# A change to a kernel

A Trainium2 kernel in Tile. Each change is traced through the code before it is run; then its result is given, and at the end why.

## The inputs

From the reference program:

~~~python
D_MODEL = 2048
BATCH = 1
SEQ = 1024
DEPTH = 1
N_MIXERS = 2
EPS = 1e-6
CONV_WIDTH = 3
CONV_DIM = D_MODEL
GLA_HEADS = 4
GLA_KEY_DIM = D_MODEL // 2
GLA_VAL_DIM = D_MODEL
GLA_HEAD_K = GLA_KEY_DIM // GLA_HEADS
GLA_HEAD_V = GLA_VAL_DIM // GLA_HEADS
GLA_GATE_RANK = 16
GATE_LOGIT_NORMALIZER = 16.0
GLA_CHUNK = 64
GLA_IN_DIM = 2 * GLA_KEY_DIM + 2 * GLA_VAL_DIM + GLA_GATE_RANK
kernel_name = "hybrid_shortconv_gla_interleaved"
_drawn_inputs = setup_inputs
def setup_inputs(seed: int = 0) -> dict:
    key = jax.random.key(seed)
    ks = jax.random.split(key, 16)
    nrm = lambda k, shape, s: jax.random.normal(k, shape, jnp.float32) * s
    return {
        "x": nrm(ks[0], (BATCH, SEQ, D_MODEL), 1.0),
        "norm0_w": 1.0 + nrm(ks[1], (D_MODEL,), 0.02),
        "conv0_w_in": nrm(ks[2], (D_MODEL, 4 * CONV_DIM), D_MODEL ** -0.5),
        "conv0_w_conv": nrm(ks[3], (CONV_DIM, CONV_WIDTH), CONV_WIDTH ** -0.5),
        "conv0_w_out": nrm(ks[4], (CONV_DIM, D_MODEL), CONV_DIM ** -0.5),
        "norm1_w": 1.0 + nrm(ks[5], (D_MODEL,), 0.02),
        "gla1_w_in": nrm(ks[6], (D_MODEL, GLA_IN_DIM), D_MODEL ** -0.5),
        "gla1_w_gk2": nrm(ks[7], (GLA_GATE_RANK, GLA_KEY_DIM), GLA_GATE_RANK ** -0.5),
        "gla1_b_gk2": nrm(ks[8], (GLA_KEY_DIM,), 0.01),
        "gla1_gn_w": 1.0 + nrm(ks[9], (GLA_HEAD_V,), 0.02),
        "gla1_w_out": nrm(ks[10], (GLA_VAL_DIM, D_MODEL), GLA_VAL_DIM ** -0.5),
        "norm_f_w": 1.0 + nrm(ks[11], (D_MODEL,), 0.02),
    }
def setup_inputs(seed=0):
    import zlib
    import numpy as np
    out = dict(_drawn_inputs(seed))
    spreads = {}
    factors = {}
    for name, (base, spread) in spreads.items():
        noise = np.random.default_rng([zlib.crc32(name.encode()), seed]).standard_normal(out[name].shape)
        drawn = base * np.exp(spread * noise) if base else spread * noise
        out[name] = __import__('jax').numpy.asarray(drawn.astype(out[name].dtype))
    for name, factor in factors.items():
        out[name] = (out[name] * factor).astype(out[name].dtype)
    return out
~~~

## The kernel

This version passes the check below.

~~~python
from contextlib import ExitStack
import concourse.bass as bass
import concourse.tile as tile
from concourse import mybir
from concourse._compat import with_exitstack
F32 = mybir.dt.float32
F32R = mybir.dt.float32r
AF = mybir.ActivationFunctionType
ALU = mybir.AluOpType
P = 128
T = 1024
D = 2048
NK = D // P
NB = 512
EPS = 1e-6
KB1 = 4
KB2 = 2
LOOKAHEAD = 2
@with_exitstack
def hybrid_kernel(
    ctx: ExitStack,
    tc: tile.TileContext,
    x: bass.AP,
    x_t: bass.AP,
    norm0_w: bass.AP,
    w_in: bass.AP,
    w_conv: bass.AP,
    w_out: bass.AP,
    norm_f_w: bass.AP,
    out: bass.AP,
):
    nc = tc.nc
    const = ctx.enter_context(tc.tile_pool(name="const", bufs=1))
    big = ctx.enter_context(tc.tile_pool(name="big", bufs=NK))
    raws = ctx.enter_context(tc.tile_pool(name="raws", bufs=3))
    whs = ctx.enter_context(tc.tile_pool(name="whs", bufs=3))
    wls = ctx.enter_context(tc.tile_pool(name="wls", bufs=3))
    psum = ctx.enter_context(tc.tile_pool(name="psum", bufs=2, space=bass.MemoryType.PSUM))
    dram = ctx.enter_context(tc.tile_pool(name="dram", bufs=1, space=bass.MemoryType.DRAM))
    n0 = const.tile([P, NK], F32, name="n0")
    wc = const.tile([P, NK, 3], F32, name="wc")
    nc.scalar.dma_start(n0, norm0_w)
    nc.scalar.dma_start(wc, w_conv)
    rstd_dram = dram.tile([T], F32, name="rstd_dram")
    y_dram = [dram.tile([P, T], F32, name=f"y_dram{c}", tag=f"y_dram{c}") for c in range(NK - 1)]
    def split_weights(raw, kb, name):
        wh = whs.tile([P, 1024], F32R, name=f"wh_{name}", tag="wh")
        wl = wls.tile([P, 1024], F32R, name=f"wl_{name}", tag="wl")
        nc.scalar.copy(wh, raw)
        nc.vector.tensor_tensor(wl, raw, wh.bitcast(F32), op=ALU.subtract)
        return wh, wl
    def prep_in(c, pair, kb):
        raw = raws.tile([P, 1024], F32, name=f"wi_{c}_{pair}_{kb}", tag="raw")
        if c == 0 and pair == 0 and kb == 0:
            for ki in range(KB1):
                nc.sync.dma_start(raw[:, ki * 256:(ki + 1) * 256], w_in[c, pair, kb][:, ki * 256:(ki + 1) * 256])
                if ki == 0:
                    load_x(0)
        else:
            nc.sync.dma_start(raw, w_in[c, pair, kb])
        return split_weights(raw, kb, f"{c}_{pair}_{kb}")
    def prep_out(half, j, kb):
        raw = raws.tile([P, 1024], F32, name=f"wo_{half}_{j}_{kb}", tag="raw")
        nc.sync.dma_start(raw, w_out[j, kb])
        return split_weights(raw, kb, f"o{half}_{j}_{kb}")
    preps = [(prep_in, (c, pair, kb)) for c in range(NK) for pair in range(2) for kb in range(NK // KB1)]
    preps += [(prep_out, (half, j, kb)) for half in range(2) for j in range(4) for kb in range(NK // KB2)]
    state = {"next": 0}
    ready = {}
    def prepare(upto):
        while state["next"] < min(upto, len(preps)):
            f, args = preps[state["next"]]
            ready[state["next"]] = f(*args)
            state["next"] += 1
    xs = {}
    def load_x(k):
        xr = raws.tile([P, T], F32, name=f"xr_{k}", tag="raw")
        nc.sync.dma_start(xr, x_t[k * P:(k + 1) * P, :])
        xt = big.tile([P, 2, T], F32R, name=f"xt_{k}", tag="big")
        nc.scalar.activation(xt[:, 0, :], xr, AF.Copy, scale=n0[:, k:k + 1])
        nc.vector.scalar_tensor_tensor(
            xt[:, 1, :], xr, n0[:, k:k + 1], xt[:, 0, :].bitcast(F32), op0=ALU.mult, op1=ALU.subtract
        )
        xs[k] = xt
    chunk = 0
    ys = {}
    with ExitStack() as ph1:
        work = ph1.enter_context(tc.tile_pool(name="work", bufs=1))
        xsq = ph1.enter_context(tc.tile_pool(name="xsq", bufs=2))
        rbc = work.tile([P, T], F32, name="rbc")
        cu = work.tile([P, T + 2], F32, name="cu")
        nc.vector.memset(cu[:, 0:2], 0.0)
        def token_scale():
            ss = const.tile([P, 2, T // P], F32, name="ss")
            xv = x.rearrange("(p j) d -> p j d", j=T // P)
            for j in range(T // P):
                for h in range(2):
                    xt = xsq.tile([P, D // 2], F32, name=f"xsq_{j}_{h}", tag="xsq")
                    nc.gpsimd.dma_start(xt, xv[:, j, h * (D // 2):(h + 1) * (D // 2)])
                    nc.scalar.activation(xt, xt, AF.Square, accum_out=ss[:, h, j:j + 1])
            ms = const.tile([P, T // P], F32, name="ms")
            nc.vector.tensor_tensor(ms, ss[:, 0, :], ss[:, 1, :], op=ALU.add)
            nc.vector.tensor_scalar(ms, ms, 1.0 / D, EPS, op0=ALU.mult, op1=ALU.add)
            pw = const.tile([P, T // P], F32, name="pw")
            nc.vector.memset(pw, -0.5)
            rs = const.tile([P, T // P], F32, name="rs")
            nc.gpsimd.tensor_tensor(rs, ms, pw, op=ALU.pow)
            nc.gpsimd.dma_start(rstd_dram.rearrange("(p j) -> p j", j=T // P), rs)
            nc.gpsimd.dma_start(rbc, rstd_dram.partition_broadcast(P))
        conv = None
        for c in range(NK):
            for pair in range(2):
                ps = psum.tile([P, 4, NB], F32, name=f"ps_{c}_{pair}", tag="ps")
                last = c == NK - 1 and pair == 1
                for kb in range(NK // KB1):
                    prepare(chunk + 1 if chunk == 0 else chunk + 1 + LOOKAHEAD)
                    wh, wl = ready.pop(chunk)
                    for ki in range(KB1):
                        k = kb * KB1 + ki
                        if k not in xs:
                            load_x(k)
                        xt = xs[k]
                        for g in range(2):
                            ws = slice((ki * 2 + g) * P, (ki * 2 + g + 1) * P)
                            for w, xi in ((wh, 0), (wh, 1), (wl, 0)):
                                for h in range(2):
                                    nc.tensor.matmul(
                                        ps[:, g * 2 + h, :],
                                        w[:, ws],
                                        xt[:, xi, h * NB:(h + 1) * NB],
                                        start=(k == 0 and w is wh and xi == 0),
                                        stop=(k == NK - 1 and w is wl),
                                    )
                        if last:
                            if k < NK - 1:
                                yr = raws.tile([P, T], F32, name=f"yr_{k}", tag="raw")
                                nc.gpsimd.dma_start(yr, y_dram[k])
                                yt = big.tile([P, 2, T], F32R, name=f"yt_{k}", tag="big")
                                nc.scalar.copy(yt[:, 0, :], yr)
                                nc.vector.tensor_tensor(yt[:, 1, :], yr, yt[:, 0, :].bitcast(F32), op=ALU.subtract)
                                ys[k] = yt
                    chunk += 1
                if c == 0 and pair == 0:
                    token_scale()
                p0 = ps[:, 0:2, :].rearrange("p h n -> p (h n)")
                p1 = ps[:, 2:4, :].rearrange("p h n -> p (h n)")
                ta = work.tile([P, T], F32, name=f"ta_{c}_{pair}", tag="ta")
                nc.vector.tensor_tensor(ta, p0, rbc, op=ALU.mult)
                if pair == 0:
                    nc.vector.tensor_tensor(cu[:, 2:], p1, rbc, op=ALU.mult)
                    nc.vector.tensor_tensor(cu[:, 2:], cu[:, 2:], ta, op=ALU.mult)
                    conv = work.tile([P, T], F32, name=f"conv_{c}", tag="conv")
                    nc.scalar.activation(conv, cu[:, 0:T], AF.Copy, scale=wc[:, c, 0:1])
                    for i in (1, 2):
                        nc.vector.scalar_tensor_tensor(
                            conv, cu[:, i:i + T], wc[:, c, i:i + 1], conv, op0=ALU.mult, op1=ALU.add
                        )
                else:
                    bg = work.tile([P, T], F32, name=f"bg_{c}", tag="bg")
                    nc.vector.tensor_tensor(bg, p1, rbc, op=ALU.mult)
                    sg = work.tile([P, T], F32, name=f"sg_{c}", tag="sg")
                    nc.scalar.activation(sg, ta, AF.Sigmoid)
                    nc.vector.tensor_tensor(bg, bg, conv, op=ALU.mult)
                    nc.vector.tensor_tensor(ta, ta, sg, op=ALU.mult)
                    nc.vector.tensor_tensor(bg, bg, ta, op=ALU.mult)
                    if c < NK - 1:
                        nc.gpsimd.dma_start(y_dram[c], bg)
                    else:
                        yt = big.tile([P, 2, T], F32R, name=f"yt_{c}", tag="big")
                        nc.scalar.copy(yt[:, 0, :], bg)
                        nc.vector.tensor_tensor(yt[:, 1, :], bg, yt[:, 0, :].bitcast(F32), op=ALU.subtract)
                        ys[c] = yt
    stage = ctx.enter_context(tc.tile_pool(name="stage", bufs=4))
    fin = ctx.enter_context(tc.tile_pool(name="fin", bufs=1))
    wf = fin.tile([P, D], F32, name="wf")
    nc.gpsimd.dma_start(wf, norm_f_w.partition_broadcast(P))
    pw1 = const.tile([P, 1], F32, name="pw1")
    nc.vector.memset(pw1, -0.5)
    for half in range(2):
        st = []
        for t in range(4):
            s = stage.tile([P, D], F32, name=f"st_{half}_{t}", tag="st")
            r0 = (half * 4 + t) * P
            nc.gpsimd.dma_start(s, x[r0:r0 + P, :])
            st.append(s)
        sums = [fin.tile([P, 4], F32, name=f"sums_{half}_{t}") for t in range(4)]
        for j in range(4):
            ps = psum.tile([P, 4, NB], F32, name=f"po_{half}_{j}", tag="ps")
            last = half == 1 and j == 3
            ws = []
            def products(k, t):
                wh, wl = ws[k // KB2]
                cs = slice((k % KB2) * NB, (k % KB2 + 1) * NB)
                r0 = (half * 4 + t) * P
                yt = ys[k]
                for yi, w in ((0, wh), (0, wl), (1, wh)):
                    nc.tensor.matmul(
                        ps[:, t, :],
                        yt[:, yi, r0:r0 + P],
                        w[:, cs],
                        start=(k == 0 and yi == 0 and w is wh),
                        stop=(k == NK - 1 and yi == 1),
                    )
            for kb in range(NK // KB2):
                prepare(chunk + 1 + LOOKAHEAD)
                ws.append(ready.pop(chunk))
                for k in range(kb * KB2, (kb + 1) * KB2):
                    for t in range(4):
                        products(k, t)
                chunk += 1
            for t in range(4):
                cols = slice(j * NB, (j + 1) * NB)
                nc.vector.tensor_tensor(st[t][:, cols], ps[:, t, :], st[t][:, cols], op=ALU.add)
                nc.scalar.activation(ps[:, t, :], st[t][:, cols], AF.Square, accum_out=sums[t][:, j:j + 1])
                if j == 3:
                    tot = fin.tile([P, 1], F32, name=f"tot_{half}_{t}")
                    nc.vector.tensor_reduce(tot, sums[t], axis=mybir.AxisListType.X, op=ALU.add)
                    nc.vector.tensor_scalar(tot, tot, 1.0 / D, EPS, op0=ALU.mult, op1=ALU.add)
                    r = fin.tile([P, 1], F32, name=f"r_{half}_{t}")
                    nc.gpsimd.tensor_tensor(r, tot, pw1, op=ALU.pow)
                    nc.vector.scalar_tensor_tensor(st[t], st[t], r, wf, op0=ALU.mult, op1=ALU.mult)
                    r0 = (half * 4 + t) * P
                    nc.scalar.dma_start(out[r0:r0 + P, :], st[t])
def kernel(**inputs):
    import numpy as np
    import concourse.bacc as bacc
    from concourse.bass_utils import run_bass_kernel_spmd
    x = np.asarray(inputs["x"])
    xf = x.reshape(T, D)
    w_in = np.asarray(inputs["conv0_w_in"]).reshape(NK // KB1, KB1, P, 4, NK, P)[:, :, :, [1, 2, 3, 0]]
    w_in = w_in.reshape(NK // KB1, KB1, P, 2, 2, NK, P).transpose(5, 3, 0, 2, 1, 4, 6)
    w_out = np.asarray(inputs["conv0_w_out"]).reshape(NK // KB2, KB2, P, 4, NB).transpose(3, 0, 2, 1, 4)
    arrays = {
        "x": xf,
        "x_t": xf.T,
        "norm0_w": np.asarray(inputs["norm0_w"]).reshape(NK, P).T,
        "w_in": w_in.reshape(NK, 2, NK // KB1, P, KB1 * 2 * P),
        "w_conv": np.asarray(inputs["conv0_w_conv"]).reshape(NK, P, 3).transpose(1, 0, 2),
        "w_out": w_out.reshape(4, NK // KB2, P, KB2 * NB),
        "norm_f_w": np.asarray(inputs["norm_f_w"]),
    }
    nc = bacc.Bacc("TRN2", target_bir_lowering=False, num_devices=1)
    given, args = {}, []
    for name, a in arrays.items():
        a = np.ascontiguousarray(a)
        given[f"in_{name}_dram"] = a
        args.append(
            nc.dram_tensor(f"in_{name}_dram", a.shape, mybir.dt.from_np(a.dtype), kind="ExternalInput").ap()
        )
    out = nc.dram_tensor("out_0_dram", (T, D), F32, kind="ExternalOutput").ap()
    with tile.TileContext(nc) as tc:
        hybrid_kernel(tc, *args, out)
    r = run_bass_kernel_spmd(nc, [given], core_ids=[0])
    return r.results[0]["out_0_dram"].reshape(x.shape)
~~~

## The check

Each version is built for the chip and then run in the instruction-level simulator with its race detector on. The run must end, and the outputs must be finite and agree with the reference within bounds. A version can fail by a data race, a semaphore race, a deadlock, NaN or inf, wrong values, a read of memory that it has not written, or a refusal by the build. The simulator fills memory that was never written with NaN and refuses most reads of bytes that still belong to an earlier tile. Tile gives a tile its slot at its first write; tiles of one tag take their slots in the order in which the code first writes them, while other ready work may be reordered; a deadlock over slots is found when the kernel is built. The race detector takes semaphore waits and drains, with what follows from them, as order. Queue order serves between TensorE's matmuls and transposes, except in the row-tile case below; on another engine it does not order a compute instruction's write after an earlier compute instruction's read, whatever the distance. It also counts as data races, when nothing orders them, two engines on one PSUM bank and 32-partition quadrant, reads included; two matmuls from different row tiles of one tiling mode into one bank and quadrant; and two Pool instructions in which different Q7 cores both read or both write the same 16 partitions, the cores being counted from each operand's start partition. A wait on an engine's compute instruction covers its earlier compute instructions. Most reads of SBUF or PSUM bytes last written under another tensor's name are refused, padding included.

## Change 1, to the kernel above

~~~diff
--- before.py
+++ after.py
@@ -5,6 +5,7 @@
 from concourse._compat import with_exitstack
 F32 = mybir.dt.float32
 F32R = mybir.dt.float32r
+BF16 = mybir.dt.bfloat16
 AF = mybir.ActivationFunctionType
 ALU = mybir.AluOpType
 P = 128
@@ -16,6 +17,7 @@
 KB1 = 4
 KB2 = 2
 LOOKAHEAD = 2
+WARMUP = 12
 @with_exitstack
 def hybrid_kernel(
     ctx: ExitStack,
@@ -40,7 +42,12 @@
     n0 = const.tile([P, NK], F32, name="n0")
     wc = const.tile([P, NK, 3], F32, name="wc")
     nc.scalar.dma_start(n0, norm0_w)
-    nc.scalar.dma_start(wc, w_conv)
+    nc.gpsimd.dma_start(wc, w_conv)
+    idle = const.tile([P, NB], BF16, name="idle")
+    nc.vector.memset(idle, 0.0)
+    warm = psum.tile([P, 4, NB], F32, name="warm", tag="ps")
+    for _ in range(WARMUP):
+        nc.tensor.matmul(warm[:, 0, :], idle[:, 0:P], idle, start=True, stop=True)
     rstd_dram = dram.tile([T], F32, name="rstd_dram")
     y_dram = [dram.tile([P, T], F32, name=f"y_dram{c}", tag=f"y_dram{c}") for c in range(NK - 1)]
     def split_weights(raw, kb, name):
@@ -52,12 +59,16 @@
     def prep_in(c, pair, kb):
         raw = raws.tile([P, 1024], F32, name=f"wi_{c}_{pair}_{kb}", tag="raw")
         if c == 0 and pair == 0 and kb == 0:
+            wh = whs.tile([P, 1024], F32R, name="wh_0_0_0", tag="wh")
+            wl = wls.tile([P, 1024], F32R, name="wl_0_0_0", tag="wl")
             for ki in range(KB1):
-                nc.sync.dma_start(raw[:, ki * 256:(ki + 1) * 256], w_in[c, pair, kb][:, ki * 256:(ki + 1) * 256])
-                if ki == 0:
-                    load_x(0)
-        else:
-            nc.sync.dma_start(raw, w_in[c, pair, kb])
+                cs = slice(ki * 256, (ki + 1) * 256)
+                nc.sync.dma_start(raw[:, cs], w_in[c, pair, kb][:, cs])
+                nc.scalar.copy(wh[:, cs], raw[:, cs])
+                nc.vector.tensor_tensor(wl[:, cs], raw[:, cs], wh[:, cs].bitcast(F32), op=ALU.subtract)
+                load_x(ki)
+            return wh, wl
+        nc.sync.dma_start(raw, w_in[c, pair, kb])
         return split_weights(raw, kb, f"{c}_{pair}_{kb}")
     def prep_out(half, j, kb):
         raw = raws.tile([P, 1024], F32, name=f"wo_{half}_{j}_{kb}", tag="raw")
@@ -74,19 +85,22 @@
             state["next"] += 1
     xs = {}
     def load_x(k):
-        xr = raws.tile([P, T], F32, name=f"xr_{k}", tag="raw")
-        nc.sync.dma_start(xr, x_t[k * P:(k + 1) * P, :])
+        xr = xstage.tile([P, T], F32, name=f"xr_{k}", tag="xs")
         xt = big.tile([P, 2, T], F32R, name=f"xt_{k}", tag="big")
-        nc.scalar.activation(xt[:, 0, :], xr, AF.Copy, scale=n0[:, k:k + 1])
-        nc.vector.scalar_tensor_tensor(
-            xt[:, 1, :], xr, n0[:, k:k + 1], xt[:, 0, :].bitcast(F32), op0=ALU.mult, op1=ALU.subtract
-        )
+        parts = 2 if k == 0 else 1
+        for i in range(parts):
+            cs = slice(i * (T // parts), (i + 1) * (T // parts))
+            nc.sync.dma_start(xr[:, cs], x_t[k * P:(k + 1) * P, cs])
+            nc.scalar.activation(xt[:, 0, cs], xr[:, cs], AF.Copy, scale=n0[:, k:k + 1])
+            nc.vector.scalar_tensor_tensor(
+                xt[:, 1, cs], xr[:, cs], n0[:, k:k + 1], xt[:, 0, cs].bitcast(F32), op0=ALU.mult, op1=ALU.subtract
+            )
         xs[k] = xt
     chunk = 0
     ys = {}
     with ExitStack() as ph1:
         work = ph1.enter_context(tc.tile_pool(name="work", bufs=1))
-        xsq = ph1.enter_context(tc.tile_pool(name="xsq", bufs=2))
+        xstage = ph1.enter_context(tc.tile_pool(name="xstage", bufs=4))
         rbc = work.tile([P, T], F32, name="rbc")
         cu = work.tile([P, T + 2], F32, name="cu")
         nc.vector.memset(cu[:, 0:2], 0.0)
@@ -95,8 +109,8 @@
             xv = x.rearrange("(p j) d -> p j d", j=T // P)
             for j in range(T // P):
                 for h in range(2):
-                    xt = xsq.tile([P, D // 2], F32, name=f"xsq_{j}_{h}", tag="xsq")
-                    nc.gpsimd.dma_start(xt, xv[:, j, h * (D // 2):(h + 1) * (D // 2)])
+                    xt = xstage.tile([P, D // 2], F32, name=f"xsq_{j}_{h}", tag="xs")
+                    nc.sync.dma_start(xt, xv[:, j, h * (D // 2):(h + 1) * (D // 2)])
                     nc.scalar.activation(xt, xt, AF.Square, accum_out=ss[:, h, j:j + 1])
             ms = const.tile([P, T // P], F32, name="ms")
             nc.vector.tensor_tensor(ms, ss[:, 0, :], ss[:, 1, :], op=ALU.add)
@@ -113,12 +127,15 @@
                 ps = psum.tile([P, 4, NB], F32, name=f"ps_{c}_{pair}", tag="ps")
                 last = c == NK - 1 and pair == 1
                 for kb in range(NK // KB1):
-                    prepare(chunk + 1 if chunk == 0 else chunk + 1 + LOOKAHEAD)
+                    prepare(chunk + 1 if chunk < NK // KB1 else chunk + 1 + LOOKAHEAD)
                     wh, wl = ready.pop(chunk)
+                    if chunk < NK // KB1:
+                        for k in range(kb * KB1, (kb + 1) * KB1):
+                            if k not in xs:
+                                load_x(k)
+                        prepare(chunk + 2)
                     for ki in range(KB1):
                         k = kb * KB1 + ki
-                        if k not in xs:
-                            load_x(k)
                         xt = xs[k]
                         for g in range(2):
                             ws = slice((ki * 2 + g) * P, (ki * 2 + g + 1) * P)
@@ -201,26 +218,39 @@
                         start=(k == 0 and yi == 0 and w is wh),
                         stop=(k == NK - 1 and yi == 1),
                     )
+            def finish(t):
+                cols = slice(j * NB, (j + 1) * NB)
+                v = st[t][:, cols]
+                nc.vector.tensor_tensor(v, ps[:, t, :], v, op=ALU.add)
+                nc.scalar.activation(ps[:, t, :], v, AF.Square, accum_out=sums[t][:, j:j + 1])
+                if j < 3:
+                    nc.vector.tensor_tensor(v, v, wf[:, cols], op=ALU.mult)
+                    return
+                tot = fin.tile([P, 1], F32, name=f"tot_{half}_{t}")
+                nc.vector.tensor_reduce(tot, sums[t], axis=mybir.AxisListType.X, op=ALU.add)
+                nc.vector.tensor_scalar(tot, tot, 1.0 / D, EPS, op0=ALU.mult, op1=ALU.add)
+                r = fin.tile([P, 1], F32, name=f"r_{half}_{t}")
+                nc.gpsimd.tensor_tensor(r, tot, pw1, op=ALU.pow)
+                r0 = (half * 4 + t) * P
+                a, b = slice(0, D // 2), slice(D // 2, D)
+                nc.scalar.activation(st[t][:, a], st[t][:, a], AF.Copy, scale=r)
+                nc.vector.tensor_scalar(st[t][:, D // 2:3 * NB], st[t][:, D // 2:3 * NB], r, None, op0=ALU.mult)
+                nc.vector.scalar_tensor_tensor(v, v, r, wf[:, cols], op0=ALU.mult, op1=ALU.mult)
+                nc.scalar.dma_start(out[r0:r0 + P, a], st[t][:, a])
+                nc.sync.dma_start(out[r0:r0 + P, b], st[t][:, b])
             for kb in range(NK // KB2):
                 prepare(chunk + 1 + LOOKAHEAD)
                 ws.append(ready.pop(chunk))
-                for k in range(kb * KB2, (kb + 1) * KB2):
-                    for t in range(4):
+                chunk += 1
+                if not last:
+                    for k in range(kb * KB2, (kb + 1) * KB2):
+                        for t in range(4):
+                            products(k, t)
+            for t in range(4):
+                if last:
+                    for k in range(NK):
                         products(k, t)
-                chunk += 1
-            for t in range(4):
-                cols = slice(j * NB, (j + 1) * NB)
-                nc.vector.tensor_tensor(st[t][:, cols], ps[:, t, :], st[t][:, cols], op=ALU.add)
-                nc.scalar.activation(ps[:, t, :], st[t][:, cols], AF.Square, accum_out=sums[t][:, j:j + 1])
-                if j == 3:
-                    tot = fin.tile([P, 1], F32, name=f"tot_{half}_{t}")
-                    nc.vector.tensor_reduce(tot, sums[t], axis=mybir.AxisListType.X, op=ALU.add)
-                    nc.vector.tensor_scalar(tot, tot, 1.0 / D, EPS, op0=ALU.mult, op1=ALU.add)
-                    r = fin.tile([P, 1], F32, name=f"r_{half}_{t}")
-                    nc.gpsimd.tensor_tensor(r, tot, pw1, op=ALU.pow)
-                    nc.vector.scalar_tensor_tensor(st[t], st[t], r, wf, op0=ALU.mult, op1=ALU.mult)
-                    r0 = (half * 4 + t) * P
-                    nc.scalar.dma_start(out[r0:r0 + P, :], st[t])
+                finish(t)
 def kernel(**inputs):
     import numpy as np
     import concourse.bacc as bacc
~~~

### Trace

1. Hunks in order.
   - `BF16` and `WARMUP = 12` are added.
   - `wc` now loads from the gpsimd queue. `idle` is a [128, 512] bf16 tile in `const`; `warm` is a PSUM tile of tag `ps`, hit by 12 matmuls.
   - `prep_in` for chunk 0 splits `raw` in four 256-column pieces and calls `load_x(ki)` after each.
   - `load_x` moves from `raws` to `xstage` tag `xs`, with two halves for k = 0.
   - `xsq` (2 slots) becomes `xstage` (4 slots); the `token_scale` loads go to tag `xs` on sync.
   - The first four chunks get a new prepare and `load_x` order.
   - `finish(t)` replaces the tail loop: `wf` is applied per column block, and the output leaves in two DMAs.
   - In the last block (`half == 1 and j == 3`) all eight chunks are gathered in `ws`, then matmuls run t-major.

2. Warm-up operands. `nc.vector.memset(idle, 0.0)` writes all of `idle` before any matmul reads it, and Tile carries the wait. lhsT is [128,128] and rhs [128,512], both bf16; the output is 512 fp32 columns, one 2 KiB bank. The Trainium skill's PSUM page permits exactly that size. Each matmul has `start=True`, so each overwrites. `warm` is never read, which leaves no stale value to carry.

3. PSUM slots. Tag `ps` has 2 slots of 4 banks, which is all 8 banks. First writes come as `warm` (slot 0), `ps_0_0` (slot 1), `ps_0_1` (slot 0, after the last warm matmul). `ps_0_1` opens each bank with a `start` at k == 0, so no warm-up bits survive. No third live tile is needed.

4. Name and order of `xstage`. `load_x` closes over a name bound in the `with` block; its first call is inside `prepare(1)`, reached in the chunk loop after that binding. At chunk 0, `prep_in` makes `xs[0..3]`; the following loop finds them present, then `prepare(2)` runs. Chunk 1 loads k = 4..7 and prepares chunk 2. Chunk 3 loads 12..15 and prepares chunk 4. Chunk 4 calls `prepare(7)`. Each `ready.pop(chunk)` has its entry. `big` receives 16 xt tiles in 16 slots.

5. Written before read. For ki = 0..3, `raw[:, cs]` is loaded, `wh[:, cs]` copied, `wl[:, cs]` subtracted; four times 256 covers 1024. For k = 0 the halves 0:512 and 512:1024 cover both planes of `xt`; other k use one slice. Is `wc` too late on gpsimd? Its first reader is the conv activation, and the dependency is tracked whichever queue issues it.

6. Slots of tag `xs`. First writes are xr_0..xr_15, then 16 xsq tiles, over 4 slots. An xr is released after its activation and `scalar_tensor_tensor`; neither needs a matmul except through a free `big` slot, and 16 suffice. An xsq is released by its in-place Square. A sync DMA waiting here waits only on work already able to run. `raws` loses xr tiles, so its pressure drops.

7. Space, in bytes per partition. `big` is 131072; `raws`, `whs` and `wls` are 12288 each: together 167936. `work`: rbc 4096, cu 4104 (4128 padded), ta, conv, bg and sg 16384, so 24608. `xstage` is 16384. `const` with 32-byte padding: 64+192+64+32+32+32+32+1024 = 1472. Total 210400, against about 208 KiB. Phase two: 167936 + 32768 for `stage` + 8192 for `wf` + at most 24 small tiles at 32 (768) + 1472 = 211136. Both fit; the margin of the second is about 1,700 bytes.

8. `finish` arithmetic. For j = 0..2, v = ps + v, Square is accumulated into `sums`, then v is multiplied by `wf`. The sums therefore precede the weight. At j = 3, columns 0:1024 get r on ScalarE, 1024:1536 get r on VectorE, and 1536:2048 get r and `wf`. Every column gets each factor once.

9. Is the in-place multiply ordered after the Square? VectorE writes v while ScalarE may be reading it; that is a tracked write after read across engines. At j = 3 ScalarE rewrites 0:1024 after VectorE's earlier multiplies, and `r` comes from gpsimd, all tracked. The output DMAs read disjoint halves, and a half-1 `st` tile needs both halves of the old one finished. `r` is a [P,1] SBUF fp32 operand, legal in all three uses. Square writes bank t of `ps` while TensorE writes bank t+1: different banks, so no collision.

10. Last block: do eight chunks fit three slots? `whs` and `wls` have `bufs=3`. The code appends `ws[0..7]` before any `products` call, then walks t = 0 with k = 0..15. At kb = 1, `prepare` emits the split of chunk 3, whose `wh` slot needs the release of `ws[0]`. `ws[0]` is read by k = 0, 1 for all of t = 0..3. In strict code order t = 0, k = 6 needs chunk 3 while t = 3, k = 0 sits behind it: that would be a cycle.

11. Is strict order forced? The four t write four separate banks of `ps`; between t = 0 and t = 1 no matmul shares output bytes or a bank. Dependencies bind only the k chain inside one t. With `ws[0..2]` present, k = 0..5 is ready for every t, so t = 1..3 may be issued while t = 0, k = 6 is blocked. After t = 3, k = 1, `ws[0]` is released and chunk 3 is written; the same then frees chunks 4 to 7 in turn. First writes within tag `wh` stay in code order. `finish(0)` needs t = 0, k = 15 only, and blocks no matmul. So no cycle exists in the dependencies, provided ready matmuls are allowed past a blocked one, which is what the check states of ready work.

12. Numerics after such reordering: `start` at k = 0, yi = 0, wh opens each t's own bank, and each bank's chain keeps its order. Groups in different banks do not clear one another, by the PSUM page's zero-region rule.

13. Weighing. The riskiest new access is the matmul on `ws[3]` in the last block, over three slots. It closes through `ps[:, t, :]`, which gives each t its own bank and leaves the matmuls of t = 1..3 ready. If the builder held TensorE to code order, a slot deadlock at build would come first. Behind that stands the margin of about 1,700 bytes. The forecast is a pass, with deadlock as the main alternative.

Verdict before the run: it passes the check (chance of passing: 68 in 100).

### Result

The version deadlocked.

~~~text
DeadlockException: Deadlock detected!
Tile wh_o1_3_3_9442 (needed by I-9444, InstTensorCopy from kernel.py::56) is waiting for a slot of tag 'wh' of pool 'whs' (bufs=3); all of that tag's slots are held by wh_o1_3_0_9363, wh_o1_3_1_9393, wh_o1_3_2_9436.
Tile wo_1_3_6_9458 (needed by I-9459, InstDMACopy from kernel.py::75) is waiting for a slot of tag 'raw' of pool 'raws' (bufs=3); all of that tag's slots are held by wo_1_3_3_9440, wo_1_3_4_9446, wo_1_3_5_9452.
If the tiles on a line above must be live at the same time, raise bufs= for their tag or give some of them another tag.
  line 281, in kernel: with tile.TileContext(nc) as tc:
~~~

## Trying a fix

Step 10 found this cycle: `wh_o1_3_3_9442` needs a slot of `whs` (bufs=3), held by `wh_o1_3_0_9363`, `wh_o1_3_1_9393` and `wh_o1_3_2_9436`; `wo_1_3_6_9458` waits behind, in `raws`. At most three chunks may stay live: run five k-major, three t-major. Eight slots exceed SBUF.

~~~diff
--- before.py
+++ after.py
@@ -243,5 +243,5 @@
                 ws.append(ready.pop(chunk))
                 chunk += 1
-                if not last:
+                if not last or kb < NK // KB2 - 1 - LOOKAHEAD:
                     for k in range(kb * KB2, (kb + 1) * KB2):
                         for t in range(4):
@@ -249,5 +249,5 @@
             for t in range(4):
                 if last:
-                    for k in range(NK):
+                    for k in range(NK - (1 + LOOKAHEAD) * KB2, NK):
                         products(k, t)
                 finish(t)
~~~

Chunks 0 to 4 of the last block are now used up in code order, so chunk 7 can take the slot of chunk 4. Chunks 5 to 7 fill the three slots while k = 10..15 runs per t, with each `finish(t)` still staggered. Each bank sees k = 0..15 once, in order. Space is unchanged, with about 1,700 bytes left by step 7. The risk is a fault elsewhere in the change that the failed build hid. Chance of passing: 88 in 100.

The patched version passed the check.

The pass confirms that three live chunks build without deadlock; the patched version was not run on a chip. The patch cures the fault. It gives up t-major order for k = 0..9: each `finish(t)` now follows 18 matmuls of its own t, not 48. "Eight slots exceed SBUF" holds for raising both `bufs` (40960 bytes against about 1,700), but in half 1 the half-0 columns of the `yt` tiles are dead: 65536 bytes, enough for eight chunks.

## Why change 1 failed

The deciding count, taken from the code, is eight chunks live in code order against `bufs=3`: with t outermost, every chunk keeps a reader in the last t. That the build did not take the matmuls of a later t first is a likely reading, since the message names no matmul. Before the change t ran inside k, so each chunk met its last reader before a fourth needed a slot.

On a chip. The build stops while the instructions are being ordered, so no program exists and nothing reaches a chip.

The trace in hindsight. Step 11 dismissed the cycle of step 10 with "t = 1..3 may be issued while t = 0, k = 6 is blocked". That turned the check's permission, "other ready work may be reordered", into a promise that blocked matmuls are passed. Separate banks in `ps[:, t, :]` show only that no data dependency forbids it. The TensorE page of the Trainium skill states that matmuls start and complete in program order, which speaks against relying on it, though it describes the engine's queue and not the build.

Step 13 named the right alternative, slot deadlock at build, and put it first among the possible failures, but still forecast a pass. The space sums of step 7, 210400 and 211136, recount correctly, and the patched version, which leaves them unchanged, passed.

To carry over. When a loop swap makes every streamed tile be read again on each outer trip, count the tiles live in code order against the tag's `bufs`. Independent PSUM banks do not show that the build will issue later matmuls past one that waits for a slot.
